# A change to a kernel

A Trainium2 kernel in Tile. Each change is traced through the code before it is run; then its result is given, and at the end why.

## The inputs

From the reference program:

~~~python
D_MODEL = 4096
BATCH = 1
SEQ = 256
DEPTH = 1
MIX_WIDTH = D_MODEL
ML_HEADS = 8
ML_DV = MIX_WIDTH // 2 // ML_HEADS
ML_DQK = ML_DV // 2
ML_WIDTH = ML_HEADS * ML_DV
ML_QK_WIDTH = ML_HEADS * ML_DQK
ML_CHUNK = 64
ML_CONV = 4
NSA_HEADS = 16
NSA_HD = (MIX_WIDTH - ML_WIDTH) // NSA_HEADS
NSA_GROUPS = 4
NSA_HPG = NSA_HEADS // NSA_GROUPS
NSA_WIDTH = NSA_HEADS * NSA_HD
NSA_KV_WIDTH = NSA_GROUPS * NSA_HD
CMP_STRIDE = 16
CMP_LEN = 2 * CMP_STRIDE
CMP_HIDDEN = 2 * NSA_HD
SEL_LEN = 64
SEL_TOPK = 16
SEL_QBLOCK = 64
WIN = 512
WIN_QBLOCK = 128
N_BRANCH = 3
REL_BUCKETS = 32
REL_MAX_DIST = 128
PLE_DIM = 256
EPS = 1e-6
NEG_INF = -1e30
FORCE_SCORE = 1e4
IN_SPLITS = (ML_QK_WIDTH, ML_QK_WIDTH, ML_WIDTH, ML_WIDTH, ML_WIDTH, ML_HEADS, ML_HEADS,
             NSA_WIDTH, NSA_KV_WIDTH, NSA_KV_WIDTH, NSA_KV_WIDTH, NSA_KV_WIDTH,
             NSA_KV_WIDTH, NSA_KV_WIDTH, NSA_HEADS * N_BRANCH, NSA_WIDTH)
IN_WIDTH = sum(IN_SPLITS)
_drawn_inputs = setup_inputs
def setup_inputs(seed: int = 0) -> dict:
    key = jax.random.key(seed)
    ks = jax.random.split(key, 20)
    L = DEPTH
    def nrm(k, shape, s):
        return s * jax.random.normal(k, shape, jnp.float32)
    return {
        'x': nrm(ks[0], (BATCH, SEQ, D_MODEL), 1.0),
        'p': nrm(ks[1], (DEPTH, BATCH, SEQ, PLE_DIM), 1.0),
        'norm_w': 1.0 + nrm(ks[2], (L, D_MODEL), 0.05),
        'w_in': nrm(ks[3], (L, D_MODEL, IN_WIDTH), D_MODEL ** -0.5),
        'ml_conv_w': nrm(ks[4], (L, ML_CONV, 2 * ML_QK_WIDTH), ML_CONV ** -0.5),
        'ml_i_bias': nrm(ks[5], (L, ML_HEADS), 0.1),
        'ml_f_bias': 3.0 + nrm(ks[6], (L, ML_HEADS), 0.5),
        'ml_head_norm_w': 1.0 + nrm(ks[7], (L, ML_HEADS, ML_DV), 0.05),
        'nsa_q_norm_w': 1.0 + nrm(ks[8], (L, NSA_HD), 0.05),
        'nsa_k_norm_w': 1.0 + nrm(ks[9], (L, N_BRANCH, NSA_HD), 0.05),
        'cmp_pe_k': nrm(ks[10], (L, CMP_LEN, NSA_HD), 0.1),
        'cmp_pe_v': nrm(ks[11], (L, CMP_LEN, NSA_HD), 0.1),
        'cmp_k_w1': nrm(ks[12], (L, CMP_LEN * NSA_HD, CMP_HIDDEN), (CMP_LEN * NSA_HD) ** -0.5),
        'cmp_k_w2': nrm(ks[13], (L, CMP_HIDDEN, NSA_HD), CMP_HIDDEN ** -0.5),
        'cmp_v_w1': nrm(ks[14], (L, CMP_LEN * NSA_HD, CMP_HIDDEN), (CMP_LEN * NSA_HD) ** -0.5),
        'cmp_v_w2': nrm(ks[15], (L, CMP_HIDDEN, NSA_HD), CMP_HIDDEN ** -0.5),
        'rel_bias': nrm(ks[16], (REL_BUCKETS, NSA_HEADS), 0.5),
        'w_out': nrm(ks[17], (L, MIX_WIDTH, D_MODEL), MIX_WIDTH ** -0.5),
        'ple_proj': nrm(ks[18], (L, PLE_DIM, D_MODEL), PLE_DIM ** -0.5),
        'ple_gate': nrm(ks[19], (L, D_MODEL, D_MODEL), D_MODEL ** -0.5),
    }
def setup_inputs(seed=0):
    import zlib
    import numpy as np
    out = dict(_drawn_inputs(seed))
    spreads = {}
    factors = {'ml_i_bias': 64.0,
     'ml_head_norm_w': 5.669,
     'nsa_q_norm_w': 8.0,
     'nsa_k_norm_w': 8.0,
     'cmp_pe_k': 8.0,
     'cmp_pe_v': 5.381,
     'rel_bias': 6.063}
    for name, (base, spread) in spreads.items():
        noise = np.random.default_rng([zlib.crc32(name.encode()), seed]).standard_normal(out[name].shape)
        drawn = base * np.exp(spread * noise) if base else spread * noise
        out[name] = __import__('jax').numpy.asarray(drawn.astype(out[name].dtype))
    for name, factor in factors.items():
        out[name] = (out[name] * factor).astype(out[name].dtype)
    return out
~~~

## The kernel

This version passes the check below. Parts that the changes do not touch are left out, as marked.

~~~python
from collections import deque
from contextlib import ExitStack
import numpy as np
import concourse.bass as bass
import concourse.tile as tile
from concourse import mybir
from concourse._compat import with_exitstack
from concourse.masks import make_identity
F32 = mybir.dt.float32
F32R = mybir.dt.float32r
AF = mybir.ActivationFunctionType
OP = mybir.AluOpType
# ... lines 13 to 27 left out
SINGLES = ["nq0", "nq1", "nq2", "nq3", "mq0", "mk0", "mq1", "mk1"]
P1, P2, P3, P4, P5 = range(-11, -6)
# ... lines 30 to 33 left out
def _plan(head, mixed, between, tail):
    p = [("C", k) for k in head]
    for m, k in zip(mixed, between):
        ms = m if isinstance(m, tuple) else (m,)
        p += [("a", x) for x in ms] + [("C", k)] + [("c", x) for x in ms]
    return p + [("C", k) for k in tail]
PROJ = [("p", 0), ("p", 1)]
# ... lines 41 to 50 stand in the diff
PLANS[1] = _plan((0,), (9, 11, 13, 3, 5, 7, 1), (2, 4, 6, 8, 10, 12, 14), (15,))
HOMES = {
    "u": {9: ("nat2", 0), 11: ("nat2", 1), 13: ("nat3", 0), 7: ("nat3", 1), 3: ("a", 0), 5: ("a", 1), 1: ("qt", None)},
    "w": {9: ("nat1", 0), 11: ("nat1", 1), 3: ("b", 0), 5: ("b", 1), 13: ("a", 0), 7: ("a", 1)},
    "x": {9: ("sq", None), 11: ("pt", None), 3: ("qt", None), 5: ("qt", None), 1: ("b", 0)},
    "y": {3: ("qt", None), 5: ("qt", None), 7: ("sq", None), 13: ("pt", None), 9: ("b", 0), 11: ("b", 1), 1: ("a", 0)},
# ... lines 57 to 64 stand in the diff
    def __init__(self, n):
        self.n, self.i, self.t = n, 0, None
@with_exitstack
def hymba_block(ctx: ExitStack, tc: tile.TileContext, a, out: bass.AP):
    nc = tc.nc
    MM = nc.tensor.matmul
    cp = ctx.enter_context(tc.tile_pool(name="consts", bufs=1))
    sm_ = ctx.enter_context(tc.tile_pool(name="smalls", bufs=1))
    wk = ctx.enter_context(tc.tile_pool(name="work", bufs=1))
    psp = ctx.enter_context(tc.tile_pool(name="psum", bufs=1, space=bass.MemoryType.PSUM))
    drp = ctx.enter_context(tc.tile_pool(name="dram", bufs=1, space=bass.MemoryType.DRAM))
    ctx.enter_context(tc.manual_schedule())
    def bank(bset, i, shape):
        if bset:
            return side(i, shape)
        return psp.tile(shape, F32, tag=f"mm{i // 2}", name=f"mm{i // 2}", bufs=2)
    def side(i, shape):
        return psp.tile(shape, F32, tag=f"sd{i}", name=f"sd{i}")
    def utile(shape):
        return wk.tile(shape, F32, tag="u", name="u", bufs=3)
# ... lines 85 to 90 left out
    def small(shape, tag, bufs=2):
        return sm_.tile(shape, F32, tag=tag, name=tag, bufs=bufs)
    later = deque()
    def const(name, shape):
        t = cp.tile(shape, F32, name=name + "_c")
        later.append(lambda: nc.sync.dma_start(t, a[name]))
# ... lines 97 to 100 left out
    warm = utile([128, 512])
    nc.vector.memset(warm, 0.0)
    nc.scalar.activation(warm[:, 0:1], warm[:, 1:2], AF.Copy)
# ... lines 104 to 116 left out
    later.append(lambda: nc.sync.dma_start(rel33[0:32, :], a["rel"]))
# ... lines 118 to 125 left out
    later.append(lambda: nc.sync.dma_start(w2, a["w2"]))
    rt = cp.tile([128, 2], F32, name="rt")
# ... lines 128 to 134 left out
    mrow = cp.tile([8, 256], F32, name="mrow")
    gt = cp.tile([128, 3, 8], F32, name="gt")
    em = cp.tile([128, 2, 8], F32, name="em")
    hss = cp.tile([128, 2, 8], F32, name="hss")
# ... lines 139 to 144 stand in the diff
    done = set()
    def step(queues=None):
        for queue in queues or (urgent, fifo):
            while queue:
                try:
                    next(queue[0])
                    return True
                except StopIteration:
                    queue.popleft()
        return False
    def step_dry(gens=dry):
        for g in list(gens):
# ... lines 157 to 159 left out
            elif got == "wait":
# ... lines 161 to 163 left out
    def require(flag):
        n = 0
        while flag not in done:
            n += 1
            assert (step() or step_dry() or step_dry(sums_of_c)) and n < 10000, flag
    def rsqrt(dst, src, n):
        nc.scalar.activation(dst, src, AF.Sqrt, scale=1.0 / n, bias=epst[0:dst.shape[0]])
        nc.vector.reciprocal(dst, dst)
    def scaled(dst, ps, t, eng):
        if eng:
            nc.scalar.activation(dst, ps, AF.Copy, scale=rt[:, t:t + 1])
        else:
            nc.vector.tensor_scalar(dst, ps, rt[:, t:t + 1], None, op0=OP.mult)
    nat = [None] * 4
    def t_rms():
        ssq = small([128, 2, 4], "ssq")
        def load(j):
            nat[j] = wk.tile([128, 2, 1024], F32, tag=f"nat{j % 2}", name=f"xn{j}")
            nc.sync.dma_start(nat[j], a["x"][:, j * 1024:(j + 1) * 1024].rearrange("(t p) c -> p t c", p=128))
        while "x15" not in done:
            yield "wait"
        load(0)
        yield "wait"
        load(1)
        for j in range(4):
            for _ in range(2):
                yield "wait"
            for t in range(2):
                nc.scalar.activation(nat[j][:, t], nat[j][:, t], AF.Square, accum_out=ssq[:, t, j:j + 1])
            yield
            if j < 2:
                load(j + 2)
        ss = small([128, 2], "ss")
        nc.vector.tensor_reduce(ss, ssq, axis=AX.X, op=OP.add)
        yield
        rsqrt(rt, ss, D)
        nc.vector.tensor_scalar(cw, knw, qnw[:, 0:1], HD ** -0.5, op0=OP.mult, op1=OP.mult)
        done.add("rt")
        yield
# ... lines 203 to 221 left out
    def evac_u(ps, flag):
        u = utile([128, 2, 512])
# ... lines 224 to 232 left out
    held = {}
    def t_c2(us):
        for kv in range(2):
            u = us[1 - kv]
# ... lines 237 to 240 left out
            nc.scalar.activation(ct[:, :, 0:128], pp[0], AF.Copy)
# ... lines 242 to 245 left out
    def t_xp():
        while "ct" not in done:
            yield "wait"
# ... lines 249 to 267 left out
    def t_small_a():
# ... lines 269 to 277 left out
        dry.append(t_onehot())
        yield
    def t_small_b():
# ... lines 281 to 289 left out
        nc.vector.scalar_tensor_tensor(na, xf, -1.0, xf, op0=OP.mult, op1=OP.min)
# ... lines 291 to 296 left out
        for t in range(2):
            c = slice(t * 128, (t + 1) * 128)
            nc.vector.tensor_tensor_scan(ft[:, c], ones, xf[:, c], 0.0, OP.mult, OP.add)
        yield
        nc.vector.tensor_sub(li, li, ft)
        nc.vector.tensor_tensor_scan(mrow[:, 0:128], li[:, 0:128], li[:, 0:128], 0.0, OP.max, OP.max)
        c0 = small([8, 1], "c0", 1)
        nc.vector.tensor_add(c0, ft[:, 127:128], mrow[:, 127:128])
        nc.vector.tensor_tensor_scan(mrow[:, 128:256], li[:, 128:256], li[:, 128:256], c0, OP.max, OP.max)
        yield
        gx = na[:, 0:128]
        nc.vector.tensor_scalar(gx, li[:, 0:128], ft[:, 127:128], None, op0=OP.add)
# ... lines 309 to 312 left out
        for i, src in enumerate((li[:, 0:128], gx, li[:, 128:256], ft[:, 0:128], ft[:, 128:256])):
            nc.tensor.transpose(p[:, i, :], src, idn[0:8, 0:8])
        yield
        nc.vector.tensor_copy(gt, p[:, 0:3, :])
        nc.scalar.activation(em, p[:, 3:5, :], AF.Exp, scale=-1.0)
        yield
    def normed(u):
# ... lines 320 to 324 left out
        nc.vector.tensor_reduce(ss, sq, axis=AX.X, op=OP.add)
        yield
        nc.scalar.activation(ss, ss, AF.Sqrt, scale=1.0 / HD, bias=epst)
        yield
        nc.vector.reciprocal(ss, ss)
        nc.vector.tensor_tensor(v, v, ss[:, :, None].to_broadcast([128, 8, 128]), op=OP.mult)
        yield
    def t_kk(us):
        sq, ss = {}, {}
        def square(br):
            sq[br] = sqtile([128, 8, 128])
            nc.scalar.activation(sq[br], us[1 - br].rearrange("p t (h d) -> p (t h) d", d=128), AF.Square)
        def total(br):
            ss[br] = small([128, 8], "ss8")
            nc.vector.tensor_reduce(ss[br], sq[br], axis=AX.X, op=OP.add)
        def root(br):
            nc.scalar.activation(ss[br], ss[br], AF.Sqrt, scale=1.0 / HD, bias=epst)
        def norm(br):
            v = us[1 - br].rearrange("p t (h d) -> p (t h) d", d=128)
            nc.vector.reciprocal(ss[br], ss[br])
            nc.vector.tensor_tensor(v, v, ss[br][:, :, None].to_broadcast([128, 8, 128]), op=OP.mult)
        def keep(br, pp):
            kh, kl = held["kh"], held["kl"]
            c = cw[:, br + 1:br + 2]
            for t in range(2):
                r = slice(t * 128, (t + 1) * 128)
                nc.scalar.activation(kh[:, :, br, r], pp[t], AF.Copy, scale=c)
                nc.vector.scalar_tensor_tensor(kl[:, :, br, r], pp[t], c, kh[:, :, br, r], op0=OP.mult, op1=OP.subtract)
# ... lines 353 to 356 left out
        square(1)
        root(0)
        yield
        total(1)
# ... lines 361 to 366 stand in the diff
        yield
        early = transposed(us[0], 0, 2)
        while "cmp" not in done:
            yield
# ... lines 371 to 376 stand in the diff
        keep(1, pp)
        yield
    def t_cmp_a(ps):
        hs = held["hs"] = pttile([128, 256])
# ... lines 381 to 385 left out
    def t_cmp_b():
# ... lines 387 to 415 left out
        nc.scalar.activation(vcmp, pv, AF.Copy)
# ... lines 417 to 419 left out
        nc.scalar.activation(kn, pk, AF.Copy, scale=ss[0:60, 0:1])
# ... lines 421 to 424 left out
        nc.vector.tensor_scalar(kct, p.rearrange("p (g b) -> p g b", b=NCMP), cw[:, 0:1], None, op0=OP.mult)
        yield
    unread = deque()
    def t_evac(ps, flag):
        held[flag] = evac_u(ps, flag)
        unread.append(flag)
        yield
    def t_nq(flag, g):
# ... lines 433 to 439 left out
        for t in range(2):
            r = slice(t * 128, (t + 1) * 128)
            nc.scalar.activation(qh[:, :, r], pp[t], AF.Copy)
            nc.vector.tensor_sub(ql[:, :, r], pp[t], qh[:, :, r])
        units = [(h, t) for h in range(4) for t in range(2)]
# ... lines 445 to 454 left out
        nc.scalar.activation(qt[:, :, 0:128], pp[0], AF.Copy)
# ... lines 456 to 461 left out
        def compressed():
# ... lines 463 to 472 left out
            for t in range(2):
                nc.vector.tensor_tensor(scv[:, 4 * t:4 * t + 4], pc[:, 4 * t:4 * t + 4],
                                        biasc[:, 8 - 8 * t:23 - 8 * t, 4 * g:4 * g + 4].rearrange("p c h -> p h c"), op=OP.add)
            m8 = small([128, 8], "mx8")
            yield
            nc.vector.tensor_reduce(m8, scv, axis=AX.X, op=OP.max)
            nc.vector.tensor_tensor(scv, scv, m8[:, :, None].to_broadcast([128, 8, NCMP]), op=OP.subtract)
# ... lines 480 to 483 left out
            nc.vector.tensor_reduce(sm, scv, axis=AX.X, op=OP.add)
            nc.vector.reciprocal(sm, sm)
            nc.vector.tensor_tensor(sm.rearrange("p (t h) -> p t h", t=2), sm.rearrange("p (t h) -> p t h", t=2),
                                    sg4[:, :, 4 * g:4 * g + 4, 0], op=OP.mult)
            yield
            nc.vector.tensor_tensor(scv, scv, sm[:, :, None].to_broadcast([128, 8, NCMP]), op=OP.mult)
# ... lines 490 to 499 left out
        def scores(i):
# ... lines 501 to 505 left out
            hi, lo = (m[:, g, :, 0:n].rearrange("p b k -> p k b") for m in (kh, kl))
# ... lines 507 to 528 left out
        def scale(i):
# ... lines 530 to 558 left out
        for i in range(11):
# ... lines 560 to 567 left out
            if i < 8:
                behind.append(lambda i=i: (coef(i), scale(i)))
# ... lines 570 to 578 left out
    def t_mqk(flag, k, j):
# ... lines 580 to 583 left out
        c = utile([128, 4, 264])
        nc.gpsimd.memset(c[:, :, 0:3], 0.0)
        yield
        nc.scalar.activation(c[:, :, 3:131], pp[0], AF.Copy)
        nc.vector.tensor_copy(c[:, :, 131:259], pp[1])
        yield
        acc = sqtile([128, 4, 256])
        for h in range(4):
            w = cwt[:, 8 * k + 4 * j + h]
            nc.vector.tensor_scalar(acc[:, h], c[:, h, 0:256], w[:, 0:1], None, op0=OP.mult)
            for i in range(1, 4):
                nc.vector.scalar_tensor_tensor(acc[:, h], c[:, h, i:i + 256], w[:, i:i + 1], acc[:, h],
                                               op0=OP.mult, op1=OP.add)
            yield
        r = wk.tile([128, 4, 256], F32, tag="qt", name="mqk", bufs=2)
        nc.scalar.activation(r, acc, AF.Silu)
        held[f"m{k}"] = r
        yield
    def t_mlstm(j):
# ... lines 603 to 617 left out
        def decay(hl):
# ... lines 619 to 623 left out
            nc.vector.tensor_tensor(tm, mb, future[:, None, :].to_broadcast([128, 2, 128]), op=OP.add)
            nc.scalar.activation(w[:, 1], mb[:, 1], AF.Exp, bias=gt[:, 1, h:h + 1], scale=-1.0)
        def decay2(hl):
            h, w, tm = 4 * j + hl, st[hl]["w"], st[hl]["tm"]
            nc.scalar.activation(w[:, 0], tm[:, 0], AF.Exp, bias=gt[:, 0, h:h + 1], scale=-1.0)
            nc.scalar.activation(w[:, 2], tm[:, 1], AF.Exp, bias=gt[:, 2, h:h + 1], scale=-1.0)
        def weigh(hl):
            sc = st[hl]["sc"] = pttile([128, 3, 128])
            nc.vector.scalar_tensor_tensor(sc, st[hl]["ps"], 128 ** -0.5, st[hl]["w"], op0=OP.mult, op1=OP.mult)
# ... lines 633 to 638 left out
        def normal(hl):
            h, n = 4 * j + hl, st[hl]["n"]
            dn = small([128, 2], "dn")
            for t in range(2):
                den = n[t][:, 256:257]
                d = dn[:, t:t + 1]
                nc.vector.tensor_tensor(d, den, em[:, t, h:h + 1], op=OP.max)
                nc.vector.scalar_tensor_tensor(d, den, -1.0, d, op0=OP.mult, op1=OP.max)
            nc.vector.reciprocal(dn, dn)
            jk = stile([128, 2, 256])
            for t in range(2):
                nc.scalar.activation(jk[:, t], n[t][:, 0:256], AF.Square, scale=dn[:, t:t + 1],
                                     accum_out=hss[:, t, h:h + 1])
                nc.scalar.activation(y[:, t, hl * 256:hl * 256 + 256], n[t][:, 0:256], AF.Copy, scale=dn[:, t:t + 1])
# ... lines 653 to 666 left out
    cb = {}
    def mixed_tiles(kp, which):
        tag, i = HOMES[which][kp]
        if tag == "pt":
            return [wk.tile([128, 4, 128], F32R, tag="pt", name="cb", bufs=2) for _ in range(2)]
        if i is None:
            t = wk.tile([128, 2, 4, 128], F32R, tag=tag, name="cb", **({"bufs": 2} if tag == "qt" else {}))
        else:
            if (which, tag) not in held:
# ... lines 676 to 681 stand in the diff
            yield "wait"
# ... lines 683 to 688 stand in the diff
            c, b = kps[i] // 2, 2 * (kps[i] % 2)
            v = f[i] = stile([128, 4, 128])
            nc.vector.tensor_add(v.rearrange("p a t -> p (a t)"), sh[c][:, b:b + 2].rearrange("p k t -> p (k t)"),
                                 sl[c][:, b:b + 2].rearrange("p k t -> p (k t)"))
            for _ in range(1 + gap):
                yield
            nc.vector.tensor_sub(v[:, 3:0:-2], v[:, 1::-1], v[:, 3:0:-2])
            nc.vector.tensor_sub(v[:, 0], v[:, 0], v[:, 3])
            nc.vector.tensor_sub(v[:, 2], v[:, 2], v[:, 0])
            for _ in range(1 + gap):
                yield
            cb[flag, kps[i]] = mixed_tiles(kps[i], flag)
            nc.scalar.activation(cb[flag, kps[i]][0], v, AF.Copy)
            yield
    def t_stat(chunks, weighted, bset=1, pace=2, pause=0):
        def chunk(c, col0, gate, flag):
            src, o = nat[col0 // 1024], col0 % 1024
            scales = col0 // 128 in weighted
            pp = [bank(bset, 2 * (c % 2) + half, [128, 2, 256]) for half in range(2)]
            for i in range(4):
                for t in range(2):
                    k = o + i * 128
                    nc.tensor.transpose(pp[i // 2][:, i % 2, t * 128:(t + 1) * 128], src[:, t, k:k + 128], idn)
# ... lines 712 to 714 left out
            for half in range(2):
                p, hs = pp[half], slice(2 * half, 2 * half + 2)
                w = [hnw[:, col0 // 128 + 2 * half + i:col0 // 128 + 2 * half + i + 1] for i in range(2)] if scales else None
                if 2 * c + half in MIXED and c >= 4:
                    f[half] = stile([128, 4, 128])
                    if scales:
                        for i in range(2):
                            nc.scalar.activation(f[half][:, 2 * i:2 * i + 2].rearrange("p a t -> p (a t)"), p[:, i],
                                                 AF.Copy, scale=w[i])
                        nc.scalar.activation(sh[c][:, hs].rearrange("p k t -> p (k t)"),
                                             f[half].rearrange("p a t -> p (a t)"), AF.Copy)
                        continue
                    nc.scalar.activation(f[half].rearrange("p a t -> p (a t)"), p.rearrange("p a t -> p (a t)"), AF.Copy)
                if scales:
                    for i in range(2):
                        nc.scalar.activation(sh[c][:, 2 * half + i], p[:, i], AF.Copy, scale=w[i])
                else:
                    nc.scalar.activation(sh[c][:, hs], p, AF.Copy)
            yield
            for half in range(2):
# ... lines 735 to 739 left out
                elif scales:
                    for i in range(2):
                        k = col0 // 128 + 2 * half + i
                        nc.vector.scalar_tensor_tensor(sl[c][:, 2 * half + i], p[:, i], hnw[:, k:k + 1],
                                                       sh[c][:, 2 * half + i], op0=OP.mult, op1=OP.subtract)
# ... lines 745 to 754 left out
            for half, v in f.items():
                cb[flag[0], 2 * c + half] = mixed_tiles(2 * c + half, flag[0])
                nc.scalar.activation(cb[flag[0], 2 * c + half][0], v, AF.Copy)
            yield
            for half, v in f.items():
                nc.vector.tensor_sub(cb[flag[0], 2 * c + half][1], v, cb[flag[0], 2 * c + half][0])
            done.add(flag + "m")
        under_way, waiting = deque(), deque(chunks)
        while under_way or waiting:
            for _ in range(len(under_way)):
                g = under_way.popleft()
                if next(g, g) is not g:
                    under_way.append(g)
            if waiting and pause <= 0 and waiting[0][2] in done:
# ... lines 769 to 775 stand in the diff
    def gemm_unit(src, mm, pre=None, post=None, kind="wide"):
        units.append(dict(src=src, mm=mm, pre=pre, post=post, kind=kind))
    ngroup = [0]
    evq = []
    def wide_group(name, w, stat_flag, post, marks=None, after=None):
        flag = f"ev_{name}"
        box = {}
        prev = evq[-2] if len(evq) >= 2 else None
        evq.append(flag)
        def start():
            if prev:
                require(prev)
            box["ps"] = [bank(0, 2 - 2 * (SINGLES.index(name) % 2), [128, 512]) for _ in range(2)]
        for u in range(16):
            def mm(hi, lo, u=u):
                for j in range(2):
# ... lines 792 to 796 left out
                    for t in range(2):
                        MM(box["ps"][t], sh[c][:, k, t * 128:(t + 1) * 128], paired(lo[:, j]), start=False, stop=last)
            def pre(u=u):
# ... lines 800 to 803 left out
            def fin(u=u):
                if marks and u % 2:
                    done.add(f"{marks}{u // 2}")
                if u == 15:
                    post(box["ps"], flag)
            gemm_unit(w[u], mm, pre, fin)
            if after:
                after(u)
    def add(*gens):
        fifo.extend(gens)
    xraw = {}
    def split_x(k):
# ... lines 816 to 819 left out
        nc.scalar.activation(sh[c][:, kk], x, AF.Copy, scale=nw[:, k:k + 1])
        nc.vector.scalar_tensor_tensor(sl[c][:, kk], x, nw[:, k:k + 1], sh[c][:, kk],
                                       op0=OP.mult, op1=OP.subtract)
    def evac(ps, flag):
        while len(unread) > 1:
            assert step()
        urgent.append(t_evac(ps, flag))
    def p1_post(name):
        kind, i = name[:2], int(name[2:])
        def post(ps, flag):
            evac(ps, flag)
            if kind == "nq":
                add(t_nq(flag, i))
# ... lines 833 to 843 stand in the diff
        box = {}
        prev = evq[-2]
        evq.append(flag)
        def pre():
            require(prev)
            box["ps"] = bank(0, 0, [128, 512])
        for u in range(4):
            def mm(hi, lo, u=u):
# ... lines 852 to 855 left out
            gemm_unit(a["w_small"][u], mm, pre if u == 0 else None,
                      (lambda: urgent.append(t_fold(box["ps"], flag))) if u == 3 else None, kind="narrow")
    cbox = {}
    def cmp_unit(u):
        def pre():
# ... lines 861 to 864 left out
        def mm(raw, _):
# ... lines 866 to 871 left out
        gemm_unit(a["w1"][u], mm, pre, (lambda: urgent.append(t_cmp_a(cbox["ps"]))) if u == 15 else None, kind="raw")
    def t_p():
        pr = utile([128, 2, 256])
# ... lines 875 to 877 left out
        nc.scalar.activation(ph, pr, AF.Copy)
# ... lines 879 to 885 left out
    def t_x1_oth(g, oth):
# ... lines 887 to 889 left out
        nc.scalar.activation(x, q6, AF.Copy)
# ... lines 891 to 895 left out
        nc.vector.scalar_tensor_tensor(nd[:, 1, 512:1024], p7, -1.0, nd[:, 1, 512:1024], op0=OP.mult, op1=OP.add)
# ... lines 897 to 902 left out
    def t_x1_own(g, own):
        while f"mix{g}" not in done:
            yield
        for j in range(2):
            for t in range(2):
                c = nat[g][:, t, 512 - 512 * j:1024 - 512 * j]
                nc.vector.tensor_add(c, own[t][j].t, c)
        done.add(f"own{g}")
        yield
    dst, same = {}, {}
    def t_in_oth(g, oth):
        p1, q5, q6, p7 = (o.t for o in oth)
        same[g] = (lambda x: x.rearrange("p (h d) -> p h d", d=256)) if g in (P4, P5) else (lambda x: x)
        f = same[g]
        if g in (P1, P2):
            us = held[f"u{g}"] = [utile([128, 2, 512]), utile([128, 2, 512])]
            d = dst[g] = lambda j, t: us[j][:, t]
        elif g == P3:
            kept = held["v"] = wk.tile([128, 2, 2, 512], F32, tag="b", name="vsw")
            d = dst[g] = lambda j, t: kept[:, t, 1 - j]
        else:
            n = g - P4
# ... lines 925 to 929 left out
        nc.scalar.activation(x, q6, AF.Copy)
        nc.scalar.activation(d(1, 0), f(p1), AF.Copy)
# ... lines 932 to 935 left out
        nc.vector.scalar_tensor_tensor(d(0, 1), f(p7), -1.0, d(0, 0), op0=OP.mult, op1=OP.add)
        done.add(f"oth{g}")
        done.add(f"mix{g}")
        yield
    def t_in_own(g, own):
# ... lines 941 to 956 stand in the diff
            dry.append(t_mix((1,), "u", "xq3"))
        elif g == P2:
            add(t_tables(), t_kk(held.pop(f"u{g}")))
        elif g == P4:
# ... lines 961 to 967 stand in the diff
        tmp = utile([128, 2, 512])
        x, v = us[0][:, 0], tmp[:, 1]
        nc.scalar.activation(tmp[:, 0], q6, AF.Copy)
        nc.scalar.activation(us[1][:, 0], p1, AF.Copy)
        nc.vector.tensor_sub(v, p1, tmp[:, 0])
        nc.vector.tensor_sub(x, q5, v)
        nc.vector.tensor_add(us[1][:, 1], p7, v)
        yield
        nc.vector.scalar_tensor_tensor(us[0][:, 1], p7, -1.0, x, op0=OP.mult, op1=OP.add)
# ... lines 977 to 983 stand in the diff
        if g == 7:
            parts = [(j, t, c) for j in range(2) for t in range(2)
                     for c in ((slice(0, 256), slice(256, 512)) if t and j else (slice(0, 512),))]
            def view(i):
                j, t, c = parts[i]
                return us[j][:, t, c], t, 512 - 512 * j + c.start, c
# ... lines 990 to 996 stand in the diff
                w = view(i)[0]
                nc.vector.tensor_tensor(w, w, pj[:, j, t, c], op=OP.mult)
            def plus(i):
                w, t, c0, c = view(i)
                n = c.stop - c.start
                nc.vector.tensor_add(w, w, x1[:, t, c0:c0 + n])
                nc.sync.dma_start(out[t * 128:(t + 1) * 128, 3072 + c0:3072 + c0 + n], w)
            for f, i in ((gate, 0), (times, 0), (plus, 0), (gate, 1), (times, 1), (gate, 2), (plus, 1), (times, 2), (gate, 3),
                         (plus, 2), (times, 3), (gate, 4), (plus, 3), (times, 4), (plus, 4)):
                f(i)
            done.add("own7")
            return
        for j in range(2):
            for t in range(2):
                nc.vector.tensor_add(us[j][:, t], own[t][j].t, us[j][:, t])
        done.add(f"own{g}")
        yield
        for j in range(2):
            u = us[j]
            nc.scalar.activation(u, u, AF.Sigmoid)
            nc.vector.tensor_tensor(u, u, pj[:, j], op=OP.mult)
            yield
            c0 = 512 - 512 * j
            nc.vector.tensor_add(u, u, x1[:, :, c0:c0 + 512])
            nc.gpsimd.dma_start(out[:, (g - 4) * 1024 + c0:(g - 4) * 1024 + c0 + 512].rearrange("(t p) c -> p t c", p=128), u)
            yield
    def t_gate_own(g, own, us):
        while f"mix{g}" not in done:
            yield
        for j in range(2):
            for t in range(2):
                nc.vector.tensor_add(us[j][:, t], own[t][j].t, us[j][:, t])
        done.add(f"own{g}")
# ... lines 1030 to 1032 left out
        for j in range(2):
            u, c0 = us[j], 512 - 512 * j
            for t in range(2):
                nc.scalar.activation(u[:, t], u[:, t], AF.Sigmoid if kind == "mo" else AF.Silu, scale=rt[:, t:t + 1])
            yield
            if kind == "mo":
                for t in range(2):
                    for h in range(2):
                        yc, n = y[:, t, c0 + 256 * h:c0 + 256 * h + 256], 4 * i + c0 // 256 + h
                        nc.vector.scalar_tensor_tensor(yc, yc, rr[:, t, n:n + 1], u[:, t, 256 * h:256 * h + 256],
                                                       op0=OP.mult, op1=OP.mult)
            else:
                nc.vector.tensor_tensor(y[:, :, c0:c0 + 512], y[:, :, c0:c0 + 512], u, op=OP.mult)
# ... lines 1046 to 1048 left out
    def emit(seq, half=None):
        for acc, s, m in seq:
            o = acc.t
            if half is not None:
                o, m = o[:, 256 * half:256 * half + 256], m[:, 128 * half:128 * half + 128]
            MM(o, s, m, start=acc.i == 0, stop=acc.i == acc.n - 1)
            acc.i += 1
    def pair_group(g, w, stat):
        plan = PLANS[g]
        bset = g % 2 if g >= -6 else 0
        mixset = "u" if g < P5 else "w" if g == P5 else stat
        before = evq[-2:]
# ... lines 1061 to 1068 stand in the diff
            if g <= -6:
                for flag in before:
                    require(flag)
            else:
# ... lines 1073 to 1075 left out
            for i, (t, j) in enumerate(((0, 0), (1, 0), (0, 1), (1, 1))):
                own[t][j].t = bank(bset, (i + 2 * (P1 < g <= -6)) % 4, [128, 512])
        def start_oth():
            if g < -6:
                while fifo:
                    step([fifo])
                shut[0] = f"oth{g}"
            else:
                require(f"own{g - 1}" if g > -6 else "ml1")
            require(f"{stat}7")
            if g >= 4:
                require(f"pj{g}")
            for i in range(4):
                oth[i].t = bank(1 - bset, i, [128, 512])
# ... lines 1090 to 1092 left out
        def product(acc, st, hi, lo):
            hi, lo = paired(hi), paired(lo)
            return [(acc, st[0], hi), (acc, st[1], hi), (acc, st[0], lo)]
        def both(*products):
            emit([p for ps in zip(*products) for p in ps])
        def mixed(kp, i):
            s = mixset if (mixset, kp) in cb else "w"
# ... lines 1100 to 1108 stand in the diff
            if g in (-1, 3):
                left[kp // 2] -= 1
                if not left[kp // 2]:
                    done.add(f"p{1 + (g == 3)}_{kp // 2}")
        first, first_a = [True], [True]
        def unit(src, split, mm, kp=None, opens=False, post=None):
            def pre():
# ... lines 1116 to 1123 left out
            units.append(dict(src=src, mm=mm, pre=pre, post=post, kind="pair", split=split))
# ... lines 1125 to 1133 left out
        def split_and_sum(r, kp=None):
# ... lines 1135 to 1138 left out
        def c_unit(kp, k, last):
            split = split_and_sum
            def mm(hi, lo):
                bl = blocks(kp)
                if last:
                    tail.append((bl, k, hi, lo))
                    if len(tail) < (4 if g == 7 else 2):
                        return
                    if g < -6:
                        for j in range(2):
# ... lines 1149 to 1157 stand in the diff
            def post():
                if k:
                    finish(kp)
            unit(w[kp, k], split, mm, kp, post=post)
        def a_units(kp):
# ... lines 1163 to 1165 left out
            def split2(r):
                raw[kp].append(r)
                opened.extend(((kp, 0), (kp, 1)))
                return split_all(r, keep=True)
            def mm1(hi, lo):
                emit(product(oth[0], blocks(kp)(0, 0), hi[:, 0], lo[:, 0]))
            def mm2(hi, lo):
                both(product(own[0][0], mixed(kp, 2), hi[:, 0], lo[:, 0]),
                     product(own[0][1], blocks(kp)(1, 0), hi[:, 1], lo[:, 1]))
            unit(w[kp, 0], split1, mm1, kp, True)
            unit(w[kp, 1], split2, mm2, kp, True)
        def c_units(kp, last):
            def mm1(hi, lo):
                both(product(oth[3], mixed(kp, 1), hi[:, 0], lo[:, 0]),
                     product(oth[1], mixed(kp, 3), hi[:, 1], lo[:, 1]))
            def mm2(hi, lo):
                both(product(oth[2], mixed(kp, 0), hi[:, 0], lo[:, 0]),
                     product(own[1][1], blocks(kp)(1, 1), hi[:, 1], lo[:, 1]))
            def post():
                finish(kp)
                if last:
                    urgent.append(t_in_oth(g, oth) if g < -6 else t_x1_oth(g, oth) if 0 <= g < 4 else t_out_oth(g, oth, us))
# ... lines 1188 to 1190 left out
            unit(None, lambda _: split_and_sum(raw[kp][1], kp), mm2, post=post)
        def p_unit(j):
            box = {}
            def pre():
                require("p")
                require(f"own{g - 1}")
                if g == 4:
                    require("r7")
                box["ps"] = [bank(1 - bset, 2 * j + t, [128, 512]) for t in range(2)]
            def mm(hi, lo):
                ps, ph, pl = box["ps"], held["ph"], held["pl"]
                for t in range(2):
                    tk = slice(t * 128, (t + 1) * 128)
                    for k in range(2):
                        MM(ps[t], ph[:, k, tk], paired(hi[:, k]), start=(k == 0), stop=False)
                        MM(ps[t], pl[:, k, tk], paired(hi[:, k]), start=False, stop=False)
                        MM(ps[t], ph[:, k, tk], paired(lo[:, k]), start=False, stop=(k == 1))
            def t_pj():
                if j == 0:
                    pj[0] = wk.tile([128, 2, 2, 512], F32, tag="a", name="pj")
                for t in range(2):
                    nc.scalar.activation(pj[0][:, j, t], box["ps"][t], AF.Copy)
# ... lines 1213 to 1219 stand in the diff
            if kind == "C":
                for k in range(2):
                    if g == P3 and i < 4:
                        for u in range(2):
                            cmp_unit(4 * i + 2 * k + u)
                    c_unit(kp, k, i >= len(plan) - (2 if g == 7 else 1 if g < -6 else 0))
            elif kind == "a":
                a_units(kp)
            elif kind == "c":
# ... lines 1229 to 1235 stand in the diff
                        after()
                    require("y5" if g == 0 else "y7")
                    load_x(g)
                units[-1]["post"] = late
        fin = units[-1]["post"]
        def end():
            if fin:
                fin()
            if g < -6:
                urgent.append(t_in_own(g, own))
                require(f"own{g}")
            elif g < 0:
                urgent.append(t_gate_own(g, own, us))
# ... lines 1249 to 1255 stand in the diff
                add(t_p())
        units[-1]["post"] = end
        units[-1]["late"] = g < -6
    done.update(f"x{c}" for c in range(8))
# ... lines 1260 to 1264 left out
    for g in (P1, P2, P3, P4):
        pair_group(g, a["w_ip"][g - P1], "x")
        if g == P1:
# ... lines 1268 to 1270 left out
    pair_group(P5, a["w_ip"][P5 - P1], "x")
# ... lines 1272 to 1278 left out
    def load(n):
        if n < 16:
            if n % 2 == 0:
                xraw[n // 2] = utile([128, 4, 256])
                nc.sync.dma_start(xraw[n // 2], a["xt"][n // 2])
        elif later:
            later.popleft()()
        raws[n] = wk.tile([128, 8, 64] if units[n]["kind"] == "narrow" else [128, 2, 512], F32, tag="raw", name="raw", bufs=RAWB)
        nc.sync.dma_start(raws[n], units[n]["src"])
# ... lines 1288 to 1291 left out
    def split_all(r, keep=False):
        hi, lo = split_tiles()
        nc.scalar.activation(hi, r, AF.Copy)
        nc.vector.tensor_sub(lo, r, hi)
        held_raw[0] -= not keep
        return hi, lo
    def split_one(r):
        hi, lo = split_tiles()
        nc.scalar.activation(hi[:, 0], r[:, 1], AF.Copy)
        nc.vector.tensor_sub(lo[:, 0], r[:, 1], hi[:, 0])
        return hi, lo
    def split_hi(n):
        if n < N and units[n]["kind"] == "wide":
            r = raws.pop(n)
            ahead[n] = (r, *split_tiles())
            nc.scalar.activation(ahead[n][1], r, AF.Copy)
    def split(n):
        if n in ahead:
            r, hi, lo = ahead.pop(n)
            nc.vector.tensor_sub(lo, r, hi)
            held_raw[0] -= 1
            splits[n] = (hi, lo)
            return
        r = raws.pop(n, None)
        if n == 0:
            hi, lo = split_tiles()
            for j in range(2):
                split_x(j)
                nc.scalar.activation(hi[:, j], r[:, j], AF.Copy)
                nc.vector.tensor_sub(lo[:, j], r[:, j], hi[:, j])
            splits[n] = (hi, lo)
            held_raw[0] -= 1
            return
        if n < 16:
            split_x(2 * n)
            split_x(2 * n + 1)
            if n == 15:
                done.add("x15")
        if units[n]["kind"] == "raw":
            splits[n] = (r, None)
        elif units[n]["kind"] == "narrow":
            hl = wk.tile([128, 8, 128], F32R, tag="whi", name="whl", bufs=LOOK + 1)
            nc.scalar.activation(hl[:, :, 0:64], r, AF.Copy)
# ... lines 1335 to 1337 left out
        elif units[n]["kind"] == "pair":
            splits[n] = units[n]["split"](r)
        else:
            splits[n] = split_all(r)
    N = len(units)
    loads = deque(n for n in range(N) if units[n]["src"] is not None)
    def load_some():
        while loads and held_raw[0] < RAWB:
# ... lines 1346 to 1352 stand in the diff
    for n in range(N):
        un, now[0] = units[n], n
        late = un.get("late")
        if n + LOOK < N and not late:
            split(n + LOOK)
        while behind:
            behind.popleft()()
        load_some()
        if un["pre"]:
            un["pre"]()
        un["mm"](*splits.pop(n))
        if un["kind"] == "raw":
            held_raw[0] -= 1
        if un["post"]:
            un["post"]()
        if late:
            split(n + LOOK)
        if n >= 3:
            step([urgent])
            if shut[0] is None or shut[0] in done:
                step([fifo])
            step_dry()
            step_dry(sums_of_c)
    while step() or step_dry():
# ... lines 1377 to 1398 left out
def _layout(i):
# ... lines 1400 to 1405 left out
    ar = {
# ... lines 1407 to 1413 left out
        "ple_proj": _blocks(i["ple_proj"][0], wide)[:, 0],
# ... lines 1415 to 1446 left out
~~~

## The check

Each version is built for the chip and then run in the instruction-level simulator with its race detector on. The run must end, and the outputs must be finite and agree with the reference within bounds. A version can fail by a data race, a semaphore race, a deadlock, NaN or inf, wrong values, a read of memory that it has not written, or a refusal by the build. The simulator fills memory that was never written with NaN and refuses most reads of bytes that still belong to an earlier tile. Tile gives a tile its slot at its first write; tiles of one tag take their slots in the order in which the code first writes them, while other ready work may be reordered; a deadlock over slots is found when the kernel is built.

## Change 1, to the kernel above

~~~diff
--- before.py
+++ after.py
@@ -41,10 +41,10 @@
 FULL = _plan((0,), (3, 5, 7, 9, 11, 13, 1), (2, 4, 6, 8, 10, 12, 14), (15,))
 SHIFT = _plan((0,), MIXED, (1, 2, 4, 6, 8, 10), (12, 14, 15))
 PLANS = {g: FULL for g in (-5, -4, -3, -2, 1, 2)}
-PLANS[P1] = _plan(range(9), (9, 11), (10, 12), (13, 14, 15))
+PLANS[P1] = _plan(range(9), (9, 11, 13), (10, 12, 14), (15,))
 PLANS[P2] = _plan((0, 1, 2, 4), (9, 11, 13, 3, 5), (6, 7, 8, 10, 12), (14, 15))
-PLANS[P3] = _plan((0, 1, 2, 4, 6), (9, 11, 5, 13), (3, 7, 8, 10), (12, 14, 15))
-PLANS[P4] = _plan((0,), (9, 11, 13, 3, 5, 1), (2, 4, 6, 7, 8, 10), (12, 14, 15))
+PLANS[P3] = _plan((0, 1, 2, 4, 6), (9, 11, 5, 13, 3), (7, 8, 10, 12, 14), (15,))
+PLANS[P4] = _plan((0,), (9, 11, 13, 3, 5, 7, 1), (2, 4, 6, 8, 10, 12, 14), (15,))
 PLANS[P5] = _plan((0, 1, 2, 4), (3, 9, 5, 11, 7), (6, 8, 10, 12, 13), (14, 15))
 PLANS[-6] = _plan((0, 1, 2, 3, 4, 5, 6, 8), (7, 9, 13), (10, 11, 12), (14, 15))
 PLANS[-5] = _plan((0,), (7, 9, 13, 11, 3, 5, 1), (2, 4, 6, 8, 10, 12, 14), (15,))
@@ -57,8 +57,8 @@
 }
 HOMES["r"] = HOMES["y"]
 PLANS[-1] = PLANS[3] = SHIFT
-PLANS[0] = _plan((0, 1, 2, 3, 4, 5, 6, 7), (9, 11, 13), (8, 10, 12), (14, 15))
-PLANS[4] = PLANS[0][:8] + PROJ + PLANS[0][8:]
+PLANS[0] = _plan((0, 1, 2, 3, 4, 5, 6), (9, 11, 13), (7, 8, 10), (12, 14, 15))
+PLANS[4] = PLANS[0][:7] + PROJ + PLANS[0][7:]
 PLANS.update({g: _plan((0,), (), (), ()) + PROJ + _plan((1,), MIXED, (2, 4, 6, 8, 10, 12), (14, 15)) for g in (5, 6)})
 PLANS[7] = _plan((0,), (), (), ()) + PROJ + _plan((), MIXED, (1, 2, 4, 6, 8, 10), (12, 14, 15))
 class Acc:
@@ -139,6 +139,7 @@
     rr = cp.tile([128, 2, 8], F32, name="rr")
     mrow_d = drp.tile([8, 256], F32, name="mrow_d")
     rext_d = drp.tile([16, 384], F32, name="rext_d")
+    cb_d = {kp: drp.tile([128, 2, 4, 128], F32R, name=f"cb_d{kp}") for kp in HOMES["u"]}
     fifo, urgent, dry, sums_of_c = deque(), deque(), [], []
     shut = [None]
     behind = deque()
@@ -361,6 +362,7 @@
         norm(0)
         yield
         root(1)
+        yield
         pp = [transposed(us[1], 0), transposed(us[1], 1)]
         yield
         norm(1)
@@ -371,6 +373,7 @@
         for i, n in enumerate(("kh", "kl")):
             held[n] = wk.tile([128, 4, 2, 256], F32R, tag=f"nat{i}", name=n)
         keep(0, pp)
+        yield
         yield
         pp = [early, transposed(us[0], 1, 3)]
         yield
@@ -676,6 +679,15 @@
                 held[which, tag] = wk.tile([128, 2, 2, 4, 128], F32R, tag=tag, name="cb")
             t = held[which, tag][:, i]
         return t[:, 0], t[:, 1]
+    def t_fetch(kps, flag, after=None):
+        while after and after not in done:
+            yield "wait"
+        for kp in kps:
+            cb[flag, kp] = mixed_tiles(kp, flag)
+            for j in range(2):
+                nc.gpsimd.dma_start(cb[flag, kp][j], cb_d[kp][:, j])
+            done.add(f"{flag}{kp // 2}m")
+            yield
     def t_mix(kps, flag, after=None, gap=0):
         f = {}
         while after and after not in done:
@@ -683,6 +695,9 @@
         for i in range(len(kps) + 1):
             if i:
                 nc.vector.tensor_sub(cb[flag, kps[i - 1]][1], f[i - 1], cb[flag, kps[i - 1]][0])
+                if flag == "u":
+                    for j in range(2):
+                        nc.gpsimd.dma_start(cb_d[kps[i - 1]][:, j], cb[flag, kps[i - 1]][j])
                 done.add(f"{flag}{kps[i - 1] // 2}m")
             if i == len(kps):
                 return
@@ -769,7 +784,7 @@
                 g = chunk(*waiting.popleft())
                 next(g)
                 under_way.append(g)
-                pause = pace
+                pause = max(pause, -0.5) + pace
             pause -= 1
             yield
     units = []
@@ -833,11 +848,11 @@
             else:
                 add(t_mqk(flag, int(kind == "mk"), i))
             if name == "nq3":
-                dry.append(t_mix((9, 11), "w", "nq3"))
-                dry.append(t_mix((3, 5), "w", "nq3"))
+                dry.append(t_fetch((9, 11), "w", "nq3"))
+                dry.append(t_fetch((3, 5), "w", "nq3"))
             if name == "mk0":
                 add(t_mlstm(0))
-                dry.append(t_mix((13, 7), "w", "ml0"))
+                dry.append(t_fetch((13, 7), "w", "ml0"))
         return post
     def small_group():
         flag = "ev_small"
@@ -941,16 +956,29 @@
         while f"mix{g}" not in done:
             yield
         d, f = dst[g], same[g]
-        for j in range(2):
-            for t in range(2):
-                nc.vector.tensor_add(d(j, t), f(own[t][j].t), d(j, t))
-        done.add(f"own{g}")
-        yield
         assert "rt" in done
-        for j in range(2):
-            for t in range(2):
-                nc.scalar.activation(d(j, t), d(j, t), AF.Copy, scale=rt[:, t:t + 1])
-            yield
+        if g >= P3:
+            tmp = [utile([128, 2, 512]), utile([128, 2, 512])]
+            for j in range(2):
+                for t in range(2):
+                    nc.scalar.activation(tmp[j][:, t], own[t][j].t, AF.Copy, scale=rt[:, t:t + 1])
+            done.add(f"own{g}")
+            yield
+            for j in range(2):
+                for t in range(2):
+                    nc.vector.scalar_tensor_tensor(d(j, t), d(j, t), rt[:, t:t + 1], f(tmp[j][:, t]),
+                                                   op0=OP.mult, op1=OP.add)
+                yield
+        else:
+            for j in range(2):
+                for t in range(2):
+                    nc.vector.tensor_add(d(j, t), f(own[t][j].t), d(j, t))
+            done.add(f"own{g}")
+            yield
+            for j in range(2):
+                for t in range(2):
+                    nc.scalar.activation(d(j, t), d(j, t), AF.Copy, scale=rt[:, t:t + 1])
+                yield
         if g == P1:
             add(t_c2(held.pop(f"u{g}")), t_small_a())
             sums_of_c.append(t_xp())
@@ -961,7 +989,7 @@
             add(t_cmp_b(), t_small_b())
         elif g == P5:
             add(t_mlstm(1))
-            dry.extend([t_mix((9,), "x"), t_mix((11, 3, 5, 1), "x", "ml1", gap=2)])
+            dry.extend([t_fetch((9,), "x"), t_fetch((11, 3, 5, 1), "x", "ml1")])
     def t_out_oth(g, oth, us):
         p1, q5, q6, p7 = (o.t for o in oth)
         us[:] = [utile([128, 2, 512]), utile([128, 2, 512])]
@@ -977,7 +1005,7 @@
         done.add(f"oth{g}")
         done.add(f"mix{g}")
         yield
-    def t_out_own(g, own, us, pj):
+    def t_out_own(g, own, us, pj, more):
         while f"mix{g}" not in done:
             yield
         x1 = nat[g - 4]
@@ -990,7 +1018,12 @@
             def gate(i):
                 j, t, c = parts[i]
                 w = view(i)[0]
-                nc.vector.tensor_add(w, own[t][j].t[:, c], w)
+                if i < 3:
+                    nc.vector.tensor_add(w, own[t][j].t, w)
+                elif i == 3:
+                    nc.vector.tensor_add(us[1][:, 1], own[1][1].t, us[1][:, 1])
+                else:
+                    nc.vector.tensor_add(w, more.t[:, c], w)
                 nc.scalar.activation(w, w, AF.Sigmoid)
             def times(i):
                 j, t, c = parts[i]
@@ -1061,8 +1094,7 @@
         evq.extend([f"own{g}"] * 2)
         nC, nM = (sum(1 for kind, _ in plan if kind == x) for x in "Ca")
         own = [[Acc(6 * nC + (0 if (t, j) == (1, 0) else 3 * nM)) for j in range(2)] for t in range(2)]
-        if g == 7:
-            own[1][1].n += 12
+        more = [Acc(12)]
         oth = [Acc(3 * nM) for _ in range(4)]
         us, pj, raw, left, tail = [], {}, {}, {c: 2 for c in range(8)}, []
         def start():
@@ -1100,9 +1132,9 @@
             return cb[s, kp][0][:, i], cb[s, kp][1][:, i]
         def new_activations(g, chunks, b):
             if g < 0:
-                add(t_stat([(c, (c * 512 + 2048) % 4096, f"p1_{c}", f"y{c}") for c in chunks], range(16), b, pace=1 + b, pause=2 - 2 * b))
+                add(t_stat([(c, (c * 512 + 2048) % 4096, f"p1_{c}", f"y{c}") for c in chunks], range(16), b, pace=1 + b / 2, pause=2 - 2 * b))
             else:
-                add(t_stat([(c, c * 512, f"p2_{c}", f"r{c}") for c in chunks], (), b, pace=1 + b, pause=2 - 2 * b))
+                add(t_stat([(c, c * 512, f"p2_{c}", f"r{c}") for c in chunks], (), b, pace=1 + b / 2, pause=2 - 2 * b))
             if b:
                 add(t_mix((3, 5, 7, MORE), "y", gap=2) if g < 0 else t_mix((3, 5, 7), "r", gap=2))
         def finish(kp):
@@ -1149,9 +1181,11 @@
                             for bl, k_, hi, lo in tail:
                                 both(*(product(own[t][j], bl(k_, t), hi[:, j], lo[:, j]) for t in range(2)))
                         return
-                    for t, j, h in ((0, 0, None), (1, 0, None), (0, 1, None), (1, 1, 0), (1, 1, 1)):
+                    more[0].t = bank(1 - bset, 0, [128, 512])
+                    for acc, t, j, h in ((own[0][0], 0, 0, None), (own[1][0], 1, 0, None), (own[0][1], 0, 1, None),
+                                         (own[1][1], 1, 1, 0), (more[0], 1, 1, 1)):
                         for bl, k_, hi, lo in tail:
-                            emit(product(own[t][j], bl(k_, t), hi[:, j], lo[:, j]), h)
+                            emit(product(acc, bl(k_, t), hi[:, j], lo[:, j]), h)
                     return
                 for j in range(2):
                     both(*(product(own[t][j], bl(k, t), hi[:, j], lo[:, j]) for t in range(2)))
@@ -1213,7 +1247,7 @@
                 if j == 1:
                     done.add(f"pj{g}")
                 yield
-            units.append(dict(src=a["ple_proj"][2 * (g - 4) + 1 - j], mm=mm, pre=pre, post=lambda: urgent.append(t_pj()),
+            units.append(dict(src=a["ple_proj"][2 * (g - 4) + 1 - j], mm=mm, pre=pre, post=lambda: (urgent.append(t_pj()), step([urgent])),
                               kind="pair", split=lambda r: split_all(r)))
         marks = max(i for i, (kind, _) in enumerate(plan) if kind == "c")
         for i, (kind, kp) in enumerate(plan):
@@ -1229,7 +1263,7 @@
                 c_units(kp, i == marks)
             else:
                 p_unit(kp)
-            if i == (7 if g == 0 else 2) and 0 <= g < 4:
+            if i == (6 if g == 0 else 2) and 0 <= g < 4:
                 after = units[-1]["post"]
                 def late(after=after):
                     if after:
@@ -1249,7 +1283,7 @@
             elif g < 4:
                 urgent.append(t_x1_own(g, own))
             else:
-                urgent.append(t_out_own(g, own, us, pj[0]))
+                urgent.append(t_out_own(g, own, us, pj[0], more[0]))
             if g in (-1, 3):
                 new_activations(g, range(2, 8), 1)
             if g == 1:
@@ -1346,7 +1380,8 @@
             held_raw[0] += 1
             load(loads.popleft())
     load_some()
-    dry.extend([t_rms(), t_mix((9, 11), "u", "x15"), t_mix((13, 3, 5, 7), "u", "own-11")])
+    dry.extend([t_rms(), t_mix((9, 13), "u", "x15"), t_mix((3, 5, 7), "u", "own-11")])
+    sums_of_c.append(t_mix((11,), "u", "x15"))
     for n in range(LOOK):
         split(n)
         load_some()
~~~

### Trace

1. Hunks in order.
- Plans: P1, P3, P4 and 0 convert kps between "C" and mixed. `PLANS[4]` splits at 7.
- New DRAM tiles `cb_d{kp}`, F32R `[128, 2, 4, 128]`.
- `t_kk`: two more yields.
- `t_fetch` added. `t_mix` stores "u" pairs to `cb_d` by GpSimd DMA.
- `t_stat`: fractional pause.
- `t_mix` for "w" and "x" becomes `t_fetch`.
- `t_in_own`: for g >= P3 it goes through two `utile` tiles.
- Group 7: new accumulator `more` in `bank(1 - bset, 0)`.
- `p_unit` post steps `urgent` at once. `load_x` of g 0 follows plan item 6.
- Initial mixes become (9,13), (3,5,7) in `dry` and (11,) in `sums_of_c`.

2. Does each plan name all 16 kps once?
P1: 0..8, then 9/10, 11/12, 13/14, then 15: 9+6+1 = 16.
P3: 0,1,2,4,6; 9,11,5,13,3 with 7,8,10,12,14; 15: 16.
P4: 0; seven mixed with seven between; 15: 16.
PLANS[0]: 0..6; 9,11,13 with 7,8,10; 12,14,15: 16.
`PLANS[4]` puts PROJ after C6. The counts `6 * nC` and `3 * nM` come from the plan, so start and stop flags follow.

3. Are the "u" pairs made before they are needed? P1 needs 9, 11, 13, and the first two generators wait only for "x15". 3, 5, 7 wait for "own-11", and P2 is the first to need 3 and 5. P4 needs 7 (in (3,5,7)) and 1 (appended at P1's end). The flags are `u{kp//2}m`, distinct because all kps are odd. `require` also runs `step_dry(sums_of_c)`, so u5m is reachable. Where a mixed unit requires its flag is left out.

4. Tile homes: 9 and 11 share `("u","nat2")`, 13 and 7 share `("u","nat3")`. `held` is tested before allocation, so whichever comes first makes the tile and the other half is written separately. No half is read before its own writes.

5. `cb_d` contents: keys are 9, 11, 13, 7, 3, 5, 1. Fetches ask for 9, 11, 3, 5, 13, 7 ("w") and 9, 11, 3, 5, 1 ("x"). All are stored by a "u" mix. The store follows `tensor_sub(cb[...][1], ...)`, so hi and lo are both written by then. Is the value right for "w" and "x"? The old mixes formed the same sums from the same `sh`, `sl`, and those next change through `p1_` chunks, gated on group -1. The values agree.

6. Is the DMA legal? Source and destination are F32R. The DMA page says a float32r destination always casts and that a cast is SWDGE only; `nc.gpsimd.dma_start` is that path. Store and fetch are ordered through the DRAM tile's tracked accesses. Distinct names give distinct tiles, as `const` relies on with one variable `t` and bufs=1. Home "pt" gives two separate tiles, and the copy goes per j, so shapes `[128, 4, 128]` match on both sides.

7. Can a fetch on the in-order GpSimd queue wait on something later? "w" 9/11 take nat1 (`kl`) after "nq3"; 3/5 take "b" (`vsw`) after "nq3"; 13/7 take "a" after "ml0". "x" 11, 3, 5, 1 wait for "ml1", when the `mqk` readers in "qt" have been emitted. "x" 9 takes "sq" without a gate, as the old mix did, a few steps earlier. The `sqtile` users printed are `t_mqk`, `t_kk` and the like, all drained by P5's `while fifo`. Inside `t_mlstm` some lines are left out. Nothing printed points forwards.

8. `t_in_own` for P3: "u" has three slots. P2's two `utile` tiles live in `t_kk`. P3's `start_oth` drains `fifo` before its oth banks, so `t_kk` is fully emitted, extra yields included. Then two tmp tiles need two of three slots. P4: `t_cmp_b` and `t_small_b` are drained likewise. P5: the single-group users are drained likewise. Arithmetic: `rt*own` in tmp, then `d*rt + tmp` equals the old `(own+d)*rt`. `f` is the 256-wide view for P4 and P5, so shapes agree. PSUM is read only by ScalarE, and `own{g}` is set after those reads.

9. The assert on "rt" now runs one stage earlier. P1 has 13*2 + 3*4 = 38 units. `t_rms` begins once x15 is split and needs roughly 16 calls: 2 for loads, 4*3 for chunks, 2 or so for the rest. That fits well before unit 37.

10. Group 7 has bset 1, so `more` uses mm0. Allocation order there: pj, then oth[0], oth[1], then `more`, which takes oth[0]'s slot. Its reader is `t_out_oth`, appended at the last c unit. Units C12 (2), C14 (2) and the first of C15 each step `urgent` before the last unit emits. The scalar and vector reads of p1 stand in its first stage, so the slot is free.

11. Counts: the tail holds four units, three matmuls each, 12 into columns 0:256 of `own[1][1]` and 12 into `more[:, 256:512]`. `own[1][1]` keeps 6*nC+3*nM, since its tail share is still 12; `more` is `Acc(12)`. The start on `more` clears bits only in its own bank. Gate 3 adds all 512 columns of `own[1][1]` to `us[1][:, 1]`; gate 4 adds `more.t[:, 256:512]`. Each product lands once, and gate 3 sigmoids only its half before gate 4 adds to the other. All 512 columns of `own[1][1]` were written by earlier C units.

12. `t_stat` with b=1: pause 0 gives starts at steps 0, 2, 3, 5, 6. Chunk c+2 reuses c's side banks (bufs=1) three steps later. The printed PSUM reads are stage 1 (ScalarE) and stage 2 (VectorE), and older chunks step first, so the banks' readers are out. The `stile` tile `f` of chunk 4 is written at step 4 and last read at step 7; chunks 5 and 6 write theirs at 6 and 7. Two may be live, as before. The bufs of `stile` and some stages are left out; with one slot, a ScalarE write could wait on a later VectorE read. This stays open.

13. `load_x` for g 0 after C6 needs y5. Chunks 4 and 5 map to columns 0..1023, which is nat[0], so y5 still covers the readers. The gates p1_c are all done by then and `require` can finish. `step([urgent])` in the `p_unit` post merely emits the front generator early.

14. Weighing: data, flags, counts and banks close. What remains is slot pressure in `stile`, from chunk overlap and from mix (11,) beside (9,13), which could give a build deadlock. The riskiest new access is the fetch from `cb_d`, closed by the store placed after the lo subtraction under the "u" flag. The forecast is a pass, with deadlock as the alternative.

Verdict before the run: it passes the check (chance of passing: 68 in 100).

### Result

The version passed the check. It also gave the right result on a Trainium2 chip.

## Why change 1 passed

A near version deadlocked:

~~~text
DeadlockException: Deadlock detected!
Tile pj_15505 (needed by I-15506, InstActivation from kernel.py::1246) is waiting for a slot of tag 'a' of pool 'work' (bufs=1); all of that tag's slots are held by pj_15025.
Tile raw_15552 (needed by I-15553, InstDMACopy from kernel.py::1321) is waiting for a slot of tag 'raw' (without tag= or offset=, a tile's tag is its name) of pool 'work' (bufs=6); all of that tag's slots are held by raw_15387, raw_15405, raw_15423, raw_15445, raw_15469, raw_15489.
If the tiles on a line above must be live at the same time, raise bufs= for their tag or give some of them another tag.
  line 1478, in kernel: with tile.TileContext(nc) as tc:
~~~

From that version to this one:

~~~diff
--- before.py
+++ after.py
@@ -1248,5 +1248,5 @@
                     done.add(f"pj{g}")
                 yield
-            units.append(dict(src=a["ple_proj"][2 * (g - 4) + 1 - j], mm=mm, pre=pre, post=lambda: urgent.appendleft(t_pj()),
+            units.append(dict(src=a["ple_proj"][2 * (g - 4) + 1 - j], mm=mm, pre=pre, post=lambda: (urgent.append(t_pj()), step([urgent])),
                               kind="pair", split=lambda r: split_all(r)))
         marks = max(i for i, (kind, _) in enumerate(plan) if kind == "c")
~~~

The tight place is tag `a` of pool `work`. The message gives it `bufs=1`, and `wk.tile([128, 2, 2, 512], F32, tag="a", name="pj")` claims it anew in each output group. Of the old output group, `p_unit` requires only `own{g - 1}`. `t_out_own` adds that flag and yields before it emits `nc.vector.tensor_tensor(u, u, pj[:, j], op=OP.mult)` for either j. So the old group's generator can still stand in `urgent` with reads of the old `pj` to come.

Here `urgent.append(t_pj())` puts the new generator behind it. `step([urgent])` advances only `queue[0]` until that one is exhausted, so the first write of the new `pj` follows every read of the old one.

The near version differs only in `urgent.appendleft(t_pj())`. The activation that fills the new `pj` is then written before those reads. It waits for the slot while the old group's later sigmoids and multiplies come after it in the code. The message shows this: pj_15505, needed by the activation I-15506, waits for tag `a`, held by pj_15025. The six `raw` tiles are likely the knock-on: units behind the stall keep them. The rule, one slot whose release needs reads that `tc.manual_schedule()` holds behind the waiting write, comes from the code and the message.

The trace in hindsight. The forecast was right, but no step decided the tight place: `pj` under tag `a` was never examined. Step 13's "merely emits the front generator early" skips that the order in `urgent` guards this slot.
Step 8 is false: "`t_cmp_b` and `t_small_b` are drained likewise". `add(t_cmp_b(), t_small_b())` runs at the end of P4's own `t_in_own`, after the two tmp tiles.
Step 1 is false: "P1, P3, P4 and 0 convert kps". `PLANS[0]` keeps 9, 11, 13 mixed and only reorders.
Step 12 is incomplete: "0, 2, 3, 5, 6" lists five starts for six chunks; the sixth is step 8. Its `stile` doubt rested on left-out bufs; the pass settles it. Steps 3 and 7 leaned on left-out lines.

To carry over. When a change reorders generators in a queue, or steps them earlier, list each single-slot tag they write and check that every read of the previous tile is emitted before the new tile's first write; a flag such as `own{g - 1}` may be set before those reads.
